# A change to a kernel

A Trainium2 kernel in Tile. Each change is traced through the code before it is run; then its result is given, and at the end why.

## The inputs

From the reference program:

~~~python
D_MODEL = 1024
BATCH = 1
SEQ = 512
DEPTH = 1
CTX_LEN = 256
GRID_W = 64
CHUNK = 128
RET_HEADS = 4
RET_DK = 256
RET_DV = 256
RET_W = RET_HEADS * RET_DK
ML_HEADS = 4
ML_DK = 256
ML_DV = 256
ML_W = ML_HEADS * ML_DK
CONV_W = 3
N_ML_GATES = 4 * ML_HEADS
N_GROUPS = 4
EXP_PER_GROUP = 8
N_EXPERTS = N_GROUPS * EXP_PER_GROUP
TOP_K = 2
D_EXPERT = 512
MOE_BLOCK = 128
DN_ALPHA = (2 * DEPTH) ** 0.25
DN_BETA = (8 * DEPTH) ** -0.25
ROPE_BASE = 10000.0
LN_EPS = 1e-5
NEG_INF = -1e30
IN_SIZES = [RET_W, RET_W, RET_W, RET_W, ML_W, ML_W, ML_W, ML_W, N_ML_GATES, D_MODEL, D_MODEL]
IN_COLS = int(sum(IN_SIZES))
IN_SPLITS = np.cumsum(IN_SIZES)[:-1].tolist()
kernel_name = "hybrid_retention_mlstm_hmoe_dit"
F32 = jnp.float32
_first_inputs = setup_inputs
_narrow_inputs = setup_inputs
~~~

The reference program's inputs, by name, type and shape:

~~~text
x: float32 [1, 512, 1024]
c: float32 [1, 1024]
ctx: float32 [1, 256, 1024]
c_ctx: float32 [1024]
w_ada: float32 [1, 1024, 6144]
b_ada: float32 [1, 6144]
w_in: float32 [1, 1024, 10256]
b_mgate: float32 [1, 16]
ml_conv_w: float32 [1, 3, 2048]
ml_conv_b: float32 [1, 2048]
ret_decay_logit: float32 [1, 2, 4]
w_ret_branch: float32 [1, 1024, 1024]
w_ml_branch: float32 [1, 1024, 1024]
w_out: float32 [1, 1024, 1024]
ln1_g: float32 [1, 1024]
ln1_b: float32 [1, 1024]
w_rg: float32 [1, 1024, 4]
b_rg: float32 [1, 4]
w_re: float32 [1, 1024, 32]
b_re: float32 [1, 32]
w_e1: float32 [1, 32, 1024, 512]
w_e3: float32 [1, 32, 1024, 512]
w_e2: float32 [1, 32, 512, 1024]
ln2_g: float32 [1, 1024]
ln2_b: float32 [1, 1024]
~~~

## The kernel

This version passes the check below. Parts that the changes do not touch are left out, as marked.

~~~python
from contextlib import ExitStack
import numpy as np
import concourse.bass as bass
import concourse.tile as tile
from concourse import mybir
from concourse.expressions import smin
F32 = mybir.dt.float32
F32R = mybir.dt.float32r
BF = mybir.dt.bfloat16
I32 = mybir.dt.int32
AF = mybir.ActivationFunctionType
OP = mybir.AluOpType
AX = mybir.AxisListType
PSUM = bass.MemoryType.PSUM
DRAM = bass.MemoryType.DRAM
P = 128
D = 1024
T = 512
TC = 256
NK = 8
# ... lines 21 to 27 stand in the diff
BIG = 1.0e30
COL = dict(rq=0, rk=1024, rv=2048, rg=3072, mq=4096, mk=5120, mv=6144, mo=7168, mg=8192, gr=8208, gm=9232)
def constants():
    f = np.float32
    p = np.arange(P)
    t = np.arange(T)
    freq = f(10000.0) ** (-np.arange(64, dtype=f) / f(64))
    pos = np.where((p < 64)[:, None], (t // 64)[None, :], (t % 64)[None, :]).astype(f)
    ang = (pos * freq[p % 64][:, None]).astype(f)
    trig = np.concatenate([np.cos(ang), np.sin(ang)], 1).astype(f)
    dist = ((np.arange(1408) - 256 - 384)[None, :] - p[:, None]).astype(f)
    dist = np.stack([np.maximum(dist[:, 256:], 0), np.minimum(dist[:, :1152], 0)])
    q = np.arange(P)
    no = f(-BIG)
    diag_f = np.where(q[None, :] >= p[:, None], f(0), no)
    diag_b = np.where(p[:, None] > q[None, :], f(0), no)
    zero = np.zeros((P, P), f)
    pen = np.concatenate([diag_f, zero, zero, diag_b], 1).astype(f)
    small = np.concatenate([
        np.eye(P, dtype=f),
        np.broadcast_to(np.arange(1, 65, dtype=f), (P, 64)),
        (p[:, None] < q[None, :]).astype(f),
        np.broadcast_to(np.arange(32, dtype=f) * 64, (P, 32)),
# ... lines 51 to 56 stand in the diff
    nc = tc.nc
    V, S, G, PE, SP = nc.vector, nc.scalar, nc.gpsimd, nc.tensor, nc.sync
    ES = ExitStack
    def dump(name, t):
        if dbg is not None and name in dbg:
# ... lines 62 to 64 left out
    root = ES()
    const = root.enter_context(tc.tile_pool(name="const", bufs=1))
    dram = root.enter_context(tc.tile_pool(name="dram", bufs=1, space=DRAM))
    tanh_d = [dram.tile([D, T], F32, name=f"tanh_d{g}") for g in range(2)]
    br_d = [dram.tile([D, T], F32, name=f"br_d{b}") for b in range(2)]
# ... lines 70 to 75 stand in the diff
    iota = small[:, 128:192]
    w_in = I["w_in"][0]
    def rsqrt(pool, var, shape, eps, scale=1.0, tag="rs", eng=None):
        e = eng or V
        v = pool.tile(shape, F32, tag=tag + "v", name="rs_v")
        e.tensor_scalar(v, var, eps, None, op0=OP.add)
        b = pool.tile(shape, I32, tag=tag + "b", name="rs_b")
        V.tensor_scalar(b, v.bitcast(I32), 1, None, op0=OP.logical_shift_right)
        y = pool.tile(shape, F32, tag=tag + "y", name="rs_y")
        V.tensor_scalar(y.bitcast(I32), b, -1, 0x5F3759DF, op0=OP.mult, op1=OP.add)
# ... lines 86 to 102 left out
        S.activation(e, e, AF.Exp, scale=-1.0)
        z = new("z")
        V.tensor_scalar(z, e, 2.0, None, op0=OP.add)
# ... lines 106 to 112 left out
        V.scalar_tensor_tensor(w, w, 1.0, z, op0=OP.add, op1=OP.mult)
        V.tensor_scalar(z, x, 0.0, None, op0=OP.min)
# ... lines 115 to 120 left out
    up = us.enter_context(tc.tile_pool(name="u", bufs=1, side="right"))
    u_lat = [up.tile([P, NK, T], F32R, name=f"u_lat{s}") for s in range(2)]
# ... lines 123 to 129 left out
    neg = [modp.tile([8, T], F32, name=f"neg{d}") for d in range(2)]
# ... lines 131 to 134 left out
    lop = stg.enter_context(tc.tile_pool(name="lo", bufs=2))
    pj = stg.enter_context(tc.tile_pool(name="pj", bufs=2, space=PSUM))
    pq = ES()
    pac = pq.enter_context(tc.tile_pool(name="pac", bufs=4, space=PSUM))
    mod_step = fill_step = iter(())
# ... lines 140 to 145 stand in the diff
            yield
    def piece_raw(src):
        raw = rawp.tile([P, NK, 256], F32, tag="raw", name="raw")
        SP.dma_start(raw, src.rearrange("(j p) f -> p j f", p=P))
        return raw
    def piece_parts(raw, rot=False):
        hi = hip.tile([P, NK, 256], F32R, tag="hi", name="w_hi")
        lo = lop.tile([P, NK, 256], F32R, tag="lo", name="w_lo")
        for a in range(2):
# ... lines 155 to 159 left out
            S.activation(h_, r_, AF.Copy)
# ... lines 161 to 168 left out
    ahead = ready.append
# ... lines 170 to 174 left out
        PE.matmul(ps, lh, rh, start=first, stop=False)
        PE.matmul(ps, lh, rl, start=False, stop=False)
        PE.matmul(ps, ll, rh, start=False, stop=last)
    def rot_cols(b):
        return lambda a: a[:, b * P:(b + 1) * P]
    def feat(ps, w, sel, u, ks=range(NK)):
        for k in ks:
            mm3(ps, (sel(w[0][:, k, :]), sel(w[1][:, k, :])), (u[0][:, k, :], u[1][:, k, :]), k == 0, k == NK - 1)
    def tok(ps, w, u, i):
# ... lines 184 to 189 left out
    sps = st.enter_context(tc.tile_pool(name="sps", bufs=1, space=PSUM))
# ... lines 191 to 194 left out
    SP.dma_start(crow[0:8, :], I["c"][0].rearrange("(j p) -> j p", p=P))
    SP.dma_start(crow[8:16, :], I["c_ctx"].rearrange("(j p) -> j p", p=P))
    xt = {}
    def row_load(i, src):
        t = sw.tile([P, 2, D], F32, tag="xt", name="xt")
        SP.dma_start(t, src.rearrange("(i p) d -> p i d", p=P))
        xt[i], xt[i + 1] = t[:, 0, :], t[:, 1, :]
    row_load(2, I["x"][0, 0:256])
    row_load(4, I["x"][0, 256:512])
    wada, brow, raws = {}, {}, []
    for n in (0, 2, 1, 3):
        wada[n] = sw.tile([P, NK, 512], F32, tag="wada", name="wada", bufs=3)
        SP.dma_start(wada[n], I["w_ada"][0, :, n * 512:(n + 1) * 512].rearrange("(j p) f -> p j f", p=P))
        brow[n] = sw.tile([1, 512], F32, tag="brow", name="brow", bufs=3)
        SP.dma_start(brow[n], I["b_ada"][0:1, n * 512:(n + 1) * 512])
        if n == 2:
            raws = [piece_raw(columns(a, 0)) for a in ("rq", "rk")]
    row_load(0, I["ctx"][0])
    lg0 = modp.tile([P, 8], F32, name="lg0")
    SP.dma_start(lg0, I["ret_decay_logit"][0].rearrange("(o a) b -> o (a b)", o=1).to_broadcast([P, 8]))
# ... lines 215 to 233 left out
    def row_turn(tiles):
        a, b = tiles[0], tiles[1] + 1
        for j in range(0, NK, 2):
            px = pj.tile([P, 2, 2, P], F32, tag="pj", name="px")
            for jj in range(2):
                for i in range(2):
                    PE.transpose(px[:, jj, i, :], xt[tiles[i]][:, (j + jj) * P:(j + jj + 1) * P], ident)
            S.activation(xn[:, j:j + 2, a * P:b * P], px.rearrange("p j i t -> p j (i t)"), AF.Copy)
    def modulation(n):
# ... lines 243 to 249 left out
        S.activation(part, pm, AF.Copy)
        pt = sps.tile([P, 512], F32, tag="pt", name="pt")
        for k in range(4):
            PE.transpose(pt[:, k * P:(k + 1) * P], part[:, k * P:(k + 1) * P], ident)
        V.tensor_reduce(mod[:, 4 * n:4 * n + 4, :], pt.rearrange("p (t g r) -> p t r g", t=4, g=4)[:, :, 0:2, :],
                        axis=AX.X, op=OP.add)
        if n >= 2:
            V.tensor_scalar(scp[:, 4 * n - 8:4 * n - 4, :], mod[:, 4 * n:4 * n + 4, :], 1.0, None, op0=OP.add)
    def modulated(v, js):
        dst, lo, hi = ((u_lat, 256, 768), (u_ctx, 0, 256))[v]
        rest = []
        for j in js:
            uu = sw.tile([P, hi - lo], F32, tag=f"uu{v}", name="uu")
            V.tensor_scalar(uu, xn[:, j, lo:hi], scp[:, j, v:v + 1], mod[:, j, v:v + 1], op0=OP.mult, op1=OP.add)
            S.activation(dst[0][:, j, :], uu, AF.Copy)
            rest.append(lambda j=j, uu=uu: V.tensor_sub(dst[1][:, j, :], uu, f32(dst[0][:, j, :])))
            if len(rest) > 1:
                rest.pop(0)()
        rest.pop()()
    first = [[pac.tile([P, T], F32, tag="acc", name="ps_q") for b in range(2)] for a in range(2)]
    EN = mybir.EngineType
    with tc.manual_schedule(engines={EN.PE, EN.DVE, EN.Activation}):
        pc = sps.tile([P, 512], F32, tag="pt", name="pc")[:, 0:16]
        PE.transpose(pc, crow, ident[0:16, 0:16])
        S.activation(csg, pc, AF.Tanh, scale=0.5)
        V.scalar_tensor_tensor(csg, csg, 1.0, pc, op0=OP.add, op1=OP.mult)
        V.tensor_scalar(cs, csg, 0.5, None, op0=OP.mult)
        for v in range(2):
            V.tensor_copy(cst.rearrange("p j (r v) -> p v j r", v=2)[:, v],
                          cs[:, 8 * v:8 * v + 8].rearrange("p (j o) -> p j o", o=1).to_broadcast([P, NK, 16]))
# ... lines 280 to 306 left out
    V.tensor_copy(lg, log_sigmoid(sp0, lg0, [P, 8], tag="lgs"))
# ... lines 308 to 453 left out
    def turn(branch, h, qh, hn, pool):
        pt = (pool or pj).tile([P, 2, 256], F32, tag="acc" if pool else "pj", name="ps_f")
# ... lines 456 to 462 left out
        ps = pst.tile([P, 256], F32, tag="ps_s", name="ps_s")
# ... lines 464 to 467 left out
    def mod_rows():
        mw = mrs.enter_context(tc.tile_pool(name="mw", bufs=2, side="right"))
        for n in range(4):
# ... lines 471 to 479 left out
            row = mw.tile([1, D], F32, tag="mrow", name="mrow_", bufs=1)
# ... lines 481 to 487 left out
    r2 = rt_s.enter_context(tc.tile_pool(name="r2", bufs=2, reuse_waits="tile"))
# ... lines 489 to 505 left out
    def rotate(dst, off, w, pss=()):
# ... lines 507 to 512 left out
        t1 = r2.tile([P, 2, T], F32, tag="rt1", name="rt1", bufs=1)
# ... lines 514 to 527 left out
        ps = pj.tile([P, 2, TC], F32, tag="pj", name="ps_k")
# ... lines 529 to 532 left out
    def ret_att(h, dec, gate):
# ... lines 534 to 536 left out
        def front(n):
            qh, kt = units[n]
# ... lines 539 to 551 left out
        for n, (qh, kt) in enumerate(units):
# ... lines 553 to 598 left out
        S.activation(y, ps, AF.Identity, bias=cw[:, f, 3:4], scale=cw[:, f, 1:2])
# ... lines 600 to 602 left out
        S.activation(t, y, AF.Tanh, scale=(1.0 if f < 8 else 16.0))
        V.scalar_tensor_tensor(y, t, 1.0, y, op0=OP.add, op1=OP.mult)
# ... lines 605 to 631 left out
    def ml_att(h, nm, gate):
# ... lines 633 to 645 left out
        def front(n):
            qh, kt = units[n]
            ps = scores(kt, qh)
            res = []
            for d in range(2):
# ... lines 651 to 655 left out
                col = aT[:, kt, 4 * d + h:4 * d + h + 1]
# ... lines 657 to 674 left out
        for n, (qh, kt) in enumerate(units):
# ... lines 676 to 680 left out
            if kt == 0:
                acc = [[pac.tile([P, 258], F32, tag="acc", name="acc") for s in range(2)] for d in range(2)]
            res = pend.pop(n)
            for d in range(2):
                if res[d] is None:
                    continue
                hl, lo, hi = res[d]
                for s in range(2):
# ... lines 689 to 691 left out
                    last = kt == 2 + 2 * qh + s if d == 0 else kt == 5
                    PE.matmul(acc[d][s], hl[0][:, sl], v[0][:, kt, :], start=(kt == 0), stop=False)
                    PE.matmul(acc[d][s], hl[0][:, sl], v[1][:, kt, :], start=False, stop=False)
                    PE.matmul(acc[d][s], hl[1][:, sl], v[0][:, kt, :], start=False, stop=last)
            if kt == 5:
                hs = []
                for s in range(2):
# ... lines 699 to 707 left out
                    S.activation(hh, acc[0][s][:, 0:256], AF.Copy, scale=rd[:, 0:1])
                    V.scalar_tensor_tensor(hh, acc[1][s][:, 0:256], rd[:, 1:2], hh, op0=OP.mult, op1=OP.add)
                    hs.append(hh)
                finish(1, h, qh, hs, gate, EPS, False)
    b2 = ES()
    def branch_in(pool, brw, b):
        raw = brw.tile([P, NK, T], F32, tag="brw", name="brw")
        for j in range(0, NK, 2):
            SP.dma_start(raw[:, j:j + 2, :], br_d[b][j * P:(j + 2) * P, :].rearrange("(j p) t -> p j t", p=P))
        hl = [pool.tile([P, NK, T], F32R, name=f"b{b}{s}") for s in range(2)]
# ... lines 718 to 720 left out
    for h in range(H):
# ... lines 722 to 724 left out
        def fill(h=h, gate=gate):
# ... lines 726 to 730 left out
            w = piece(I["w_ret_branch"][0, :, 0:256])
# ... lines 732 to 736 left out
            for c in range(2):
                yield
                tg = att.tile([P, T], F32, tag="tg", name="tg")
                SP.dma_start(tg, tanh_d[0][c * P:(c + 1) * P, :])
                ps = pj.tile([P, T], F32, tag="pj", name="ps_b")
# ... lines 742 to 744 left out
        nxt = ready.pop()
# ... lines 746 to 749 left out
    if dbg is not None and "br0" in dbg:
# ... lines 751 to 755 left out
    y1 += [y1p.tile([P, T], F32, name=f"y1{f}") for f in range(2, NK)]
    tgp = b1.enter_context(tc.tile_pool(name="tgp", bufs=2))
    mpool = b1.enter_context(tc.tile_pool(name="mpool", bufs=1))
    def branch(b, hl, wname):
        for n in range(0 if b else 1, 4):
            w = piece(I[wname][0, :, 256 * n:256 * n + 256])
            if b == 1:
                w_out(n)
            for c in range(2):
                f = 2 * n + c
                tg = tgp.tile([P, T], F32, tag="tg", name="tg")
                SP.dma_start(tg, tanh_d[b][f * P:(f + 1) * P, :])
                ps = pj.tile([P, T], F32, tag="pj", name="ps_b")
# ... lines 769 to 782 left out
    yp = rights.enter_context(tc.tile_pool(name="yp", bufs=1, side="right"))
    y, wo = [], []
    for g in range(2):
        y.append([yp.tile([P, NK, 256], F32R, name=f"y{g}{s}") for s in range(2)])
        wo.append([yp.tile([P, NK, 512], F32R, name=f"wo{g}{s}") for s in range(2)])
    wp = ES()
    g1p = wp.enter_context(tc.tile_pool(name="g1p", bufs=1, side="right"))
    def w_out(n):
        c = slice(256 * n, 256 * n + 256)
        raw = rawp.tile([P, NK, 256], F32, tag="raw", name="raw")
        SP.dma_start(raw, I["w_out"][0, :, c].rearrange("(j p) f -> p j f", p=P))
        g1 = g1p.tile([P, 256], F32, tag="g1", name="g1")
        SP.dma_start(g1, mod_d[0, c].rearrange("(o d) -> o d", o=1).to_broadcast([P, 256]))
        S.activation(g1, g1, AF.Copy, scale=0.5)
        G.tensor_mul(raw, raw, g1.rearrange("p (o f) -> p o f", o=1).to_broadcast([P, NK, 256]))
        for k_ in range(0, NK, 2):
            split(wo[n // 2], raw[:, k_:k_ + 2, :], lambda a: a[:, k_:k_ + 2, 256 * (n % 2):256 * (n % 2) + 256])
    branch(1, mhl, "w_ml_branch")
    b1.close()
    fp.close()
# ... lines 803 to 810 stand in the diff
        slots.extend((pool, f"w{len(slots) + i}") for i in range(n))
    pieces = [(e, m) for e in range(NE) for m in range(3)]
    W = {}
    loads = []
    def load(n):
# ... lines 816 to 818 left out
        pool, tag = slots[n % sum(RING)]
        if m < 2:
            t = pool.tile([P, NK, FE], F32, tag=tag, name=f"w{m}")
            src = I[("w_e1", "w_e3")[m]][0, e].rearrange("(p j) f -> p j f", j=NK)
        else:
            t = pool.tile([P, 4, D], F32, tag=tag, name="w2")
            src = I["w_e2"][0, e].rearrange("(j p) f -> p j f", p=P)
        loads.append(SP.dma_start(t, src))
        if n >= 10:
            tc.add_manual_dep(loads[n].ins, loads[n - 3].ins.name,
                              mybir.DependencyInfo(mybir.DependencyClass.Sync, mybir.DependencyReason.DATA),
                              reason="few loads under way, so that a store never queues behind many")
        W.setdefault(e, []).append(t)
    ring_slots(RING[0], "left", root)
    po = ES()
    gps = root.enter_context(tc.tile_pool(name="gps", bufs=1, space=PSUM))
# ... lines 835 to 840 stand in the diff
        SP.dma_start(t, src.rearrange("(o d) -> o d", o=1).to_broadcast([P, D]))
        return t
    l1g = rows(xp, "l1g", I["ln1_g"][0])
    l1b = rows(xp, "l1b", I["ln1_b"][0])
    xrs = [xp.tile([P, D], F32, name=f"xr{i}") for i in range(4)]
    wr = bc.tile([P, NK, 36], F32, name="wr")
    SP.dma_start(wr[:, :, 0:4], I["w_rg"][0].rearrange("(p j) e -> p j e", j=NK))
    SP.dma_start(wr[:, :, 4:36], I["w_re"][0].rearrange("(p j) e -> p j e", j=NK))
    rb = bc.tile([P, 36], F32, name="rb")
    SP.dma_start(rb[:, 0:4], I["b_rg"][0:1, :].to_broadcast([P, 4]))
    SP.dma_start(rb[:, 4:36], I["b_re"][0:1, :].to_broadcast([P, 32]))
    rc = bc.tile([P, 192], F32, name="rc")
    SP.dma_start(rc, I["small"][:, 192:384])
    down = rc[:, 160:192]
    big = bc.tile([P, 4], F32, name="big")
    V.memset(big, -BIG)
    tri = bc.tile([P, P], BF, name="tri")
    V.tensor_copy(tri, rc[:, 0:128])
# ... lines 859 to 873 stand in the diff
        r = bc.tile([P, D], F32, name=name)
        V.tensor_copy(r.rearrange("p (j q) -> p q j", j=NK), t.rearrange("p (q j) -> p q j", j=NK))
        return r
    sh2 = permuted("sh2", mod_d[1])
    sc2 = permuted("sc2", mod_d[2])
    V.tensor_scalar(sc2, sc2, 1.0, None, op0=OP.add)
    def rsqrt1(var, eps):
        v = p2.tile([P, 1], F32, tag="rnv", name="rs_v")
        V.tensor_scalar(v, var, eps, None, op0=OP.add)
        yield
        y = p2.tile([P, 1], F32, tag="rny", name="rs_y", bufs=4)
        V.tensor_scalar(y.bitcast(I32), v.bitcast(I32), -0.5, 0x5F3759DF, op0=OP.mult, op1=OP.add)
# ... lines 886 to 902 left out
        live = dict(enumerate(gens))
# ... lines 904 to 917 left out
    onesf = bc.tile([P, P], F32, name="onesf2")
    V.memset(onesf, 1.0)
    fr = bc.tile([P, 4, NK], F32, name="fr")
    for a, src in enumerate((I["ln1_g"][0], I["ln1_b"][0], mod_d[1], mod_d[2])):
        SP.dma_start(fr[:, a, :], src.rearrange("(p j) -> p j", j=NK))
    V.tensor_scalar(fr[:, 3, :], fr[:, 3, :], 1.0, None, op0=OP.add)
    def each(a, js):
        return fr[:, a, js].rearrange("p (j o) -> p j o", o=1).to_broadcast([P, 4, 36])
    pc = pr.tile([P, 144], F32, tag="ps_l", name="ps_c")
    for hf in range(2):
        js = slice(4 * hf, 4 * hf + 4)
        R = p2.tile([P, D], F32, tag="up", name="R")[:, 0:576].rearrange("p (j a e) -> p j a e", j=4, a=4)
        G.tensor_mul(R[:, :, 3, :], wr[:, js, :], each(2, js))
        G.tensor_mul(R[:, :, 2, :], wr[:, js, :], each(3, js))
        G.tensor_mul(R[:, :, 0, :], R[:, :, 2, :], each(1, js))
        G.tensor_mul(wr[:, js, :], R[:, :, 2, :], each(0, js))
# ... lines 934 to 937 left out
    C = bc.tile([P, 4, 36], F32, name="C")
    V.tensor_copy(C.rearrange("p a e -> p (a e)"), pc)
    V.tensor_add(C[:, 3, :], C[:, 3, :], rb)
    def over(a, t, n):
        return a.rearrange("p (t o) -> p t o", o=1).to_broadcast([P, t, n])
    def first_max(src, nt, n, tag):
        m = p2.tile([P, 2], F32, tag="m" + tag, name="m")[:, 0:nt]
        V.reduce_max(m, src, axis=AX.X)
        yield
        c = p2.tile([P, 2, n], F32, tag="c" + tag, name="c", bufs=1)[:, 0:nt]
        for t in range(nt):
            V.scalar_tensor_tensor(c[:, t, :], src[:, t, :], m[:, t:t + 1], down[:, 0:n], op0=OP.is_equal, op1=OP.mult)
        yield
        mx = p2.tile([P, 2], F32, tag="mx" + tag, name="mx")[:, 0:nt]
        V.reduce_max(mx, c, axis=AX.X)
        yield
        return m, c, mx
    def route(i, nt, lt):
        ts = slice(i, i + nt)
# ... lines 957 to 962 left out
        le = p2.tile([P, 2, NE], F32, tag="le", name="le", bufs=1)[:, 0:nt]
        V.tensor_add(le.rearrange("p t (g e) -> p t g e", g=4), lt[:, :, 4:36].rearrange("p t (g e) -> p t g e", g=4),
                     out_[:, 0:nt].rearrange("p t (g o) -> p t g o", o=1).to_broadcast([P, nt, 4, 8]))
        yield
        Ef = Ea[:, ts]
        m1, c, mx = yield from first_max(le, nt, NE, "1")
        V.tensor_tensor(Ef[:, :, 0, :], c, over(mx, nt, NE), op=OP.is_equal)
# ... lines 970 to 972 left out
        m2_, c, mx = yield from first_max(le, nt, NE, "2")
        V.tensor_tensor(Ef[:, :, 1, :], c, over(mx, nt, NE), op=OP.is_equal)
        yield
        V.tensor_add(Eb[:, ts, :], Ef[:, :, 0, :], Ef[:, :, 1, :])
        ps = pr.tile([P, 2, NE], F32, tag="ps_r", name="ps_r")[:, 0:nt]
# ... lines 978 to 982 left out
        def ranked():
            V.scalar_tensor_tensor(rm[:, ts, :], ps, 1.0, Eb[:, ts, :], op0=OP.add, op1=OP.mult)
            rr = p2.tile([P, 2, 2, NE], F32, tag="rr", name="rr", bufs=1)[:, 0:nt]
            yield
            V.tensor_mul(rr, Ef, ps.rearrange("p t (o e) -> p t o e", o=1).to_broadcast([P, nt, 2, NE]))
            yield
            V.tensor_reduce(rank[:, ts, :], rr, axis=AX.X, op=OP.add)
        def weights():
# ... lines 991 to 998 left out
            V.reduce_sum(sm, ex, axis=AX.X)
# ... lines 1000 to 1004 left out
            V.tensor_scalar(wk[:, ts, 0], sm, 1.0 / ALPHA, None, op0=OP.mult)
            yield
            V.tensor_mul(wk[:, ts, 1], wk[:, ts, 0], ed)
        return counted, ranked, weights
    for i in range(4):
        SP.dma_start(xrs[i], I["x"][0, i * P:(i + 1) * P, :])
    for n in range(RING[0]):
        load(n)
    def affine(z, st, dst, gain, bias, by=lambda a: a):
        mv, rs = st
        V.scalar_tensor_tensor(by(dst), z, mv[:, 0:1], by(gain), op0=OP.subtract, op1=OP.mult)
        V.scalar_tensor_tensor(dst, dst, rs, bias, op0=OP.mult, op1=OP.add)
    def affine_a(z, st, dst, gain, bias, by=lambda a: a, eng=G):
        mv, rs = st
        nb = p2.tile([P, 1], F32, tag="nb", name="nb")
        V.scalar_tensor_tensor(nb, mv[:, 0:1], -1.0, rs, op0=OP.mult, op1=OP.mult)
# ... lines 1021 to 1037 stand in the diff
            pso[i, c] = gps.tile([P, 512], F32, tag=f"g{2 * i % 4 + c}", name="ps_o")
        for kt in ks:
            mm3(pso[i, c], [a[:, kt, i % 2 * P:i % 2 * P + P] for a in y[i // 2]], [a[:, kt, :] for a in wo[c]],
                kt == 0, kt == NK - 1)
    def residual(i, c):
# ... lines 1043 to 1045 left out
        z = xrs[i]
# ... lines 1047 to 1050 left out
    def turn(i):
        zj = xrs[i].rearrange("p (q j) -> p j q", j=NK)
        for b in range(2):
            ps = pr.tile([P, 512], F32, tag="ps_t", name="ps_t", bufs=2)
            for j in range(4):
                PE.transpose(ps[:, j * P:(j + 1) * P], zj[:, 4 * b + j, :], ident)
            ZT[i, b] = ps
    def row_logits(i, b):
        zT = p2.tile([P, 4, P], F32, tag="zT", name="zT", bufs=1)
        S.activation(zT, ZT[i, b], AF.Copy)
# ... lines 1061 to 1064 left out
    def norm1(i):
        affine(xrs[i], ONE[i], xrs[i], l1g, l1b)
        BN[i] = bn_of(xrs[i], "2")
    def norm1_steps(i):
        mv, rs = ONE[i]
        z = xrs[i]
        V.scalar_tensor_tensor(z, z, mv[:, 0:1], l1g, op0=OP.subtract, op1=OP.mult)
        yield
        V.scalar_tensor_tensor(z, z, rs, l1b, op0=OP.mult, op1=OP.add)
        yield
        BN[i] = bn_of(z, "2")
    def keep(i):
        S.dma_start(x1_d[i * P:(i + 1) * P, :], xrs[i])
# ... lines 1078 to 1088 left out
    def new_up(i):
        UP[i] = p2.tile([P, D], F32, tag="up", name="up")
    def norm2(i, fn, js=slice(0, NK), **kw):
        c = slice(js.start * P, js.stop * P)
        fn(xrs[i].rearrange("p (q j) -> p q j", j=NK)[:, :, js], TWO[i], UP[i][:, c], sc2[:, c], sh2[:, c],
           lambda a: a.rearrange("p (j q) -> p q j", q=P), **kw)
# ... lines 1095 to 1109 stand in the diff
        def last_half(i):
            yield from residual(i, 1)
            yield from first_norm(i)
        def second(i):
            TWO[i] = yield from aggregate(BN[i])
# ... lines 1115 to 1128 left out
        keep(0)
# ... lines 1130 to 1137 left out
        part_1(0, G)
# ... lines 1139 to 1142 left out
        keep(1)
        part_2(0, G)
# ... lines 1145 to 1159 left out
        part_1(1, G)
# ... lines 1161 to 1163 left out
        keep(2)
        cnt0()
        part_2(1, G)
# ... lines 1167 to 1174 left out
        run(residual(3, 1))
        turn(3)
        row_logits(3, 0)
        row_logits(3, 1)
        run(first_norm(3), second(2), logits(2, lt2[:, 0, :]), wts0())
# ... lines 1180 to 1188 stand in the diff
            yield from second(3)
            yield from logits_a(3)
            yield
            yield from logits_b(3, lt3[:, 0, :])
        (cnt2, rank2, wts2), *_ = run(route(2, 1, lt2), last_norm())
# ... lines 1194 to 1205 stand in the diff
        cnt3()
# ... lines 1207 to 1215 stand in the diff
    for b in range(4):
        PE.matmul(cp, ones, Eb[:, b, :], start=(b == 0), stop=(b == 3))
    cnt = moec.tile([P, NE], I32, name="cnt")
    V.tensor_copy(cnt, cp)
    nblk = moec.tile([P, NE], I32, name="nblk")
    V.tensor_scalar(nblk, cnt, 31, None, op0=OP.add)
    V.tensor_scalar(nblk, nblk, 5, None, op0=OP.logical_shift_right)
    wp.close()
    rights.close()
    ring_slots(RING[1], "right", root)
    po.close()
    mo = ES()
    ring_slots(RING[2], "left", mo)
    mr = mo.enter_context(tc.tile_pool(name="mr", bufs=2, side="right", reuse_waits="tile"))
    mb = mo.enter_context(tc.tile_pool(name="mb", bufs=2, reuse_waits="tile"))
    m1p = mo.enter_context(tc.tile_pool(name="m1p", bufs=1, reuse_waits="tile"))
    hps = mo.enter_context(tc.tile_pool(name="hps", bufs=2, space=PSUM))
# ... lines 1233 to 1257 stand in the diff
            tc.declare_no_dep(o.ins, q_.ins, reason="each slot has its own rows")
# ... lines 1259 to 1266 stand in the diff
        return t
    def turned(h):
        pt = tps.tile([P, 512], F32, tag="tp", name="ps_ht")[:, 0:P].rearrange("p (c s) -> p c s", c=2)
        for c in range(2):
            PE.transpose(pt[:, c, :], h[:, c * P:(c + 1) * P], ident[0:64, 0:64])
# ... lines 1272 to 1282 stand in the diff
    def output_q(h, w2, yq):
        hT = turned(h)
        py = yps.tile([P, 512], F32, tag="py", name="ps_y")
        for kt in range(4):
            for a in range(4):
# ... lines 1288 to 1342 stand in the diff
        nil = m1p.tile([P, NE], F32, tag="nil", name="nil")
# ... lines 1344 to 1351 stand in the diff
        for a, src in enumerate((eoff, obase)):
            V.tensor_mul(rr, E8, src.rearrange("p (o e) -> p o e", o=1).to_broadcast([P, 8, NE]))
            V.reduce_sum(sel[:, a, :], rr, axis=AX.X)
        r8 = rank.rearrange("p i k -> p (i k)")
        V.scalar_tensor_tensor(sel[:, 1, :], sel[:, 1, :], -64.0, sel[:, 0, :], op0=OP.add, op1=OP.subtract)
        V.tensor_scalar(sel[:, 2, :], r8, 63.5, None, op0=OP.is_gt)
# ... lines 1358 to 1363 stand in the diff
            n = nb
# ... lines 1365 to 1388 stand in the diff
    def slot(n, name):
        pool, tag = slots[n % sum(RING)]
        return pool.tile([P, 4, D], F32, tag=tag, name=name)
    x1 = slot(96, "x1")
    SP.dma_start(x1, x1_d.rearrange("(i p) d -> p i d", p=P))
    l2 = slot(97, "l2")
    for a, name in enumerate(("ln2_g", "ln2_b")):
        SP.dma_start(l2[:, a, :], I[name][0:1, :].to_broadcast([P, D]))
    ys = [slot(98 + k, "ys") for k in range(2)]
    p2 = mb
    dg = l2[:, 2, :].rearrange("p (a q) -> p a q", q=P)
    for i in range(4):
        for k in range(2):
            V.tensor_scalar(dg[:, 2 * i + k, :], ident, wk[:, i, k:k + 1], None, op0=OP.mult)
    for i in range(4):
        for k in range(2):
            G.indirect_dma_start(out=ys[k][:, i, :], out_offset=None, in_=y_d,
                                 in_offset=bass.IndirectOffsetOnAxis(ap=yrow[:, i, k:k + 1], axis=0),
                                 bounds_check=64 * NE + 1535, oob_is_err=False)
    zs = []
    for i in range(4):
        banks = ((gps, "g0"), (gps, "g1")), ((gps, "g2"), (gps, "g3")), ((hps, "ph"), (hps, "ph")), ((yps, "py"), (tps, "tp"))
        zs.append([pool.tile([P, 512], F32, tag=tag, name="ps_z") for pool, tag in banks[i]])
        for c, ps in enumerate(zs[i]):
            PE.matmul(ps, ident, x1[:, i, 512 * c:512 * c + 512], start=True, stop=False)
    def total(i):
# ... lines 1415 to 1417 left out
        if i == 0:
            for c, ps in enumerate(zs[i]):
                h = slice(512 * c, 512 * c + 512)
                V.scalar_tensor_tensor(x1[:, i, h], ys[1][:, i, h], wk[:, i, 1:2], ps, op0=OP.mult, op1=OP.add)
            zs[i] = [x1[:, i, 0:512], x1[:, i, 512:1024]]
        bn = p2.tile([P, 2, 6], F32, tag="bn", name="bn")
        for c, ps in enumerate(zs[i]):
# ... lines 1425 to 1427 left out
        if i == 3:
            for c, ps in enumerate(zs[i]):
                h = slice(512 * c, 512 * c + 512)
                V.scalar_tensor_tensor(x1[:, i, h], ps, mv[:, 0:1], l2[:, 0, h], op0=OP.subtract, op1=OP.mult)
            for c in range(2):
                h = slice(512 * c, 512 * c + 512)
                V.scalar_tensor_tensor(x1[:, i, h], x1[:, i, h], rs, l2[:, 1, h], op0=OP.mult, op1=OP.add)
                SP.dma_start(out[i * P:(i + 1) * P, h], x1[:, i, h])
# ... lines 1436 to 1438 left out
        for c, ps in enumerate(zs[i]):
            S.activation(x1[:, i, 512 * c:512 * c + 512], ps, AF.Identity, bias=nb, scale=rs)
    def finish_row(i):
        for c in range(2):
            h = slice(512 * c, 512 * c + 512)
            z = x1[:, i, h]
            V.tensor_mul(z, z, l2[:, 0, h])
            yield
            G.tensor_add(z, z, l2[:, 1, h])
# ... lines 1448 to 1454 left out
    root.close()
# ... lines 1456 to 1458 left out
def kernel(**inputs):
# ... lines 1460 to 1463 left out
    for name, a in [(n, inputs[n]) for n in _INS] + list(constants().items()):
        a = np.ascontiguousarray(a)
        arrays[f"in_{name}_dram"] = a
        aps[name] = nc.dram_tensor(f"in_{name}_dram", a.shape, mybir.dt.from_np(a.dtype), kind="ExternalInput").ap()
    out = nc.dram_tensor("out_0_dram", (T, D), F32, kind="ExternalOutput").ap()
# ... lines 1469 to 1471 left out
    return np.asarray(r.results[0]["out_0_dram"]).reshape(1, T, D)
~~~

## The check

Each version is built for the chip and then run in the instruction-level simulator with its race detector on. The run must end, and the outputs must be finite and agree with the reference within bounds. A version can fail by a data race, a semaphore race, a deadlock, NaN or inf, wrong values, a read of memory that it has not written, or a refusal by the build. The simulator fills memory that was never written with NaN and refuses most reads of bytes that still belong to an earlier tile. Tile gives a tile its slot at its first write; tiles of one tag take their slots in the order in which the code first writes them, while other ready work may be reordered; a deadlock over slots is found when the kernel is built.

## Change 1, to the kernel above

~~~diff
--- before.py
+++ after.py
@@ -21,7 +21,8 @@
 H = 4
 NE = 32
 FE = 512
-RING = (2, 6, 2)
+RING = (2, 6, 3)
+NC = 112
 YB = 2
 ALPHA = 2.0 ** 0.25
 EPS = 1e-5
@@ -51,6 +52,8 @@
         np.broadcast_to(np.arange(32, 0, -1, dtype=f), (P, 32)),
         (p[:, None] <= q[None, :]).astype(f),
         (p[:, None] >= q[None, :]).astype(f),
+        (4 * (128 * np.arange(4)[None, :] + p[:, None])).astype(f),
+        (p[:, None] // 32).astype(f),
     ], 1).astype(f)
     return {"trig": trig, "dist": dist, "pen": pen, "small": np.ascontiguousarray(small)}
 def build(tc, I, out, dbg=None):
@@ -70,6 +73,8 @@
     mod_d = dram.tile([4, D], F32, name="mod_d")
     x1_d = dram.tile([T, D], F32, name="x1_d")
     y_d = dram.tile([NE * 64 + 1536, D], F32, name="y_d")
+    u_d = dram.tile([4 * T, 256], F32, name="u_d")
+    inv_d = dram.tile([32 * NC, 1], I32, name="inv_d")
     small = const.tile([P, 192], F32, name="small")
     SP.dma_start(small, I["small"][:, 0:192])
     ident = small[:, 0:128]
@@ -140,6 +145,7 @@
     def y_fill():
         plain = modp.tile([P, P], F32, name="plain")
         V.tensor_scalar(plain, aT[:, 0, 0:1].to_broadcast([P, P]), 0.0, 0.0, op0=OP.min, op1=OP.max)
+        SP.dma_start(inv_d.rearrange("(s c) o -> s (c o)", c=NC), plain[0:32, 0:NC].bitcast(I32))
         for a in range(28):
             SP.dma_start(y_d[P * a:P * a + P, :].rearrange("p (a f) -> p a f", f=P),
                          plain.rearrange("p (o f) -> p o f", o=1).to_broadcast([P, NK, P]))
@@ -803,8 +809,6 @@
     stg.close()
     pa.close()
     moec = root.enter_context(tc.tile_pool(name="moec", bufs=1))
-    u2p = root.enter_context(tc.tile_pool(name="u2p", bufs=1))
-    u2 = [u2p.tile([P, 4, D], BF, name=f"u2{s}") for s in range(3)]
     slots = []
     def ring_slots(n, side, stack):
         pool = stack.enter_context(tc.tile_pool(name=f"ring{len(slots)}", bufs=1, side=side, reuse_waits="tile"))
@@ -835,6 +839,7 @@
     pr = po.enter_context(tc.tile_pool(name="pr", bufs=1, space=PSUM))
     xp = po.enter_context(tc.tile_pool(name="xp", bufs=1))
     bc = po.enter_context(tc.tile_pool(name="bc", bufs=1))
+    u2 = [bc.tile([P, 4, D], BF, name=f"u2{s}") for s in range(3)]
     p2 = po.enter_context(tc.tile_pool(name="p2", bufs=2))
     def rows(pool, name, src):
         t = pool.tile([P, D], F32, name=name)
@@ -859,15 +864,19 @@
     ones = bc.tile([P, P], BF, name="ones")
     V.memset(ones, 1.0)
     Eb = bc.tile([P, 4, NE], BF, name="Eb")
-    rm = moec.tile([P, 4, NE], F32, name="rm")
+    rm = bc.tile([P, 4, NE], F32, name="rm")
     wk = moec.tile([P, 4, 2], F32, name="wk")
     rank = moec.tile([P, 4, 2], F32, name="rank")
     yrow = moec.tile([P, 4, 2], I32, name="yrow")
     Ea = moec.tile([P, 4, 2, NE], F32, name="Ea")
     obase = moec.tile([P, NE], F32, name="obase")
-    orow = moec.tile([P, NE], I32, name="orow")
+    ocol = moec.tile([P, NE], I32, name="ocol")
     eoff = moec.tile([P, NE], F32, name="eoff")
     SP.dma_start(eoff, I["small"][:, 320:352])
+    own = moec.tile([P, 5], F32, name="own")
+    SP.dma_start(own, I["small"][:, 640:645])
+    owni = moec.tile([P, 5], I32, name="owni")
+    V.tensor_copy(owni, own)
     def permuted(name, src):
         t = p2.tile([P, D], F32, tag="up", name="rw")
         SP.dma_start(t, src.rearrange("(o d) -> o d", o=1).to_broadcast([P, D]))
@@ -1021,17 +1030,14 @@
         S.activation(by(dst), z, AF.Identity, bias=nb, scale=rs)
         G.tensor_mul(dst, dst, gain)
         eng.tensor_add(dst, dst, bias)
-    def xg_banks(GN, n):
-        ts = [gps.tile([P, NK // n, GN, 64], F32, tag=f"g{a}", name="xg") for a in range(n)]
-        return ts
     def one_hot(sg, i, e, GN):
         V.tensor_tensor(sg, iota[:, 0:64].rearrange("p (o s) -> p o s", o=1).to_broadcast([P, GN, 64]),
                         rm[:, i, e:e + GN].rearrange("p (e o) -> p e o", o=1).to_broadcast([P, GN, 64]), op=OP.is_equal)
     def gather_of(xg, sg, i):
         for j in range(NK):
             for s_ in range(3):
-                PE.matmul(xg[j // 4][:, j % 4], u2[s_][:, i, j * P:(j + 1) * P], sg,
-                          start=(i == 0 and s_ == 0 and j % 4 == 0), stop=(i == 3 and s_ == 2 and j % 4 == 3))
+                PE.matmul(xg[j // 2][:, j % 2], u2[s_][:, i, j * P:(j + 1) * P], sg,
+                          start=(i == 0 and s_ == 0 and j % 2 == 0), stop=(i == 3 and s_ == 2 and j % 2 == 1))
     BN, ONE, TWO, LT, UP, LP, ZT, pso = {}, {}, {}, {}, {}, {}, {}, {}
     def product(i, c, ks):
         if ks[0] == 0:
@@ -1095,15 +1101,16 @@
     def part_1(i, eng, js=slice(0, NK)):
         c = slice(js.start * P, js.stop * P)
         S.activation(u2[0][:, i, c], UP[i][:, c], AF.Copy)
-        eng.tensor_sub(UP[i][:, c], UP[i][:, c], u2[0][:, i, c])
+        S.dma_start(u_d[4 * P * i:4 * P * i + 4 * P, :].rearrange("(p a) f -> p (a f)", a=4)[:, c], UP[i][:, c])
+        eng.tensor_sub(xrs[i][:, c], UP[i][:, c], u2[0][:, i, c])
     def part_2(i, eng, js=slice(0, NK)):
         c = slice(js.start * P, js.stop * P)
-        S.activation(u2[1][:, i, c], UP[i][:, c], AF.Copy)
-        eng.tensor_sub(u2[2][:, i, c], UP[i][:, c], u2[1][:, i, c])
+        S.activation(u2[1][:, i, c], xrs[i][:, c], AF.Copy)
+        eng.tensor_sub(u2[2][:, i, c], xrs[i][:, c], u2[1][:, i, c])
     lt01 = p2.tile([P, 2, 36], F32, tag="lt", name="lt")
     lt2 = p2.tile([P, 1, 36], F32, tag="lt1", name="lt1")
     lt3 = p2.tile([P, 1, 36], F32, tag="lt1", name="lt1")
-    sg0 = bc.tile([P, 4, 2, 64], BF, name="sg0")
+    sg0 = bc.tile([P, 4, 4, 64], BF, name="sg0")
     with tc.manual_schedule(engines={EN.PE, EN.DVE, EN.Activation, EN.Pool}):
         def first_norm(i):
             ONE[i] = yield from aggregate(BN[i])
@@ -1180,9 +1187,9 @@
         new_up(2)
         norm2(2, affine_a)
         part_1(2, G)
-        xg = xg_banks(2, 2)
+        xg = [gps.tile([P, 2, 4, 64], F32, tag=f"g{a}", name="xg") for a in range(4)]
         for b in range(2):
-            one_hot(sg0[:, b], b, 0, 2)
+            one_hot(sg0[:, b], b, 0, 4)
         gather_of(xg, sg0[:, 0], 0)
         def last_norm():
             yield from norm1_steps(3)
@@ -1194,12 +1201,13 @@
         cnt2()
         gather_of(xg, sg0[:, 1], 1)
         part_2(2, G)
+        keep(3)
         new_up(3)
         lo, hi = slice(0, 5), slice(5, 8)
         norm2(3, affine_a, hi)
         norm2(3, affine, lo)
         run(rank2())
-        one_hot(sg0[:, 2], 2, 0, 2)
+        one_hot(sg0[:, 2], 2, 0, 4)
         gather_of(xg, sg0[:, 2], 2)
         part_1(3, V, lo)
         (cnt3, rank3, wts3), = run(route(3, 1, lt3))
@@ -1207,9 +1215,8 @@
         part_2(3, V, lo)
         part_1(3, G, hi)
         part_2(3, G, hi)
-        keep(3)
         run(rank3())
-        one_hot(sg0[:, 3], 3, 0, 2)
+        one_hot(sg0[:, 3], 3, 0, 4)
         gather_of(xg, sg0[:, 3], 3)
         run(wts2(), wts3())
     cp = pr.tile([P, 512], F32, tag="ps_t", name="ps_c", bufs=2)[:, 0:NE]
@@ -1233,25 +1240,25 @@
     tps = mo.enter_context(tc.tile_pool(name="tps", bufs=1, space=PSUM))
     yps = mo.enter_context(tc.tile_pool(name="yps", bufs=1, space=PSUM))
     g2q = m1p.tile([P, 256], F32, name="g2q")
-    rme = m1p.tile([P, 4, 2], F32, name="rme")
     scat = []
-    def gather(e, GN):
-        sg = m1p.tile([P, 4, 4, 64], BF, tag="sg", name="sg")[:, :, 0:GN]
-        for i in range(4):
-            one_hot(sg[:, i], i, e, GN)
-        xg = xg_banks(GN, 4 if GN == 4 else 2)
-        step = NK // len(xg)
-        for j in range(NK):
-            for i in range(4):
-                for s_ in range(3):
-                    PE.matmul(xg[j // step][:, j % step], u2[s_][:, i, j * P:(j + 1) * P], sg[:, i],
-                              start=(i == 0 and s_ == 0), stop=(i == 3 and s_ == 2))
-        return xg
-    def slots_in(xg, n, GN):
-        xT = mb.tile([P, NK, 64], F32, tag="xT", name="xT")
-        step = 4 if GN == 2 else 2
-        for j in range(0, NK, step):
-            V.tensor_copy(xT[:, j:j + step, :], xg[j // step][:, :, n, :])
+    def slots_of():
+        return mb.tile([P, 2, 4, 32], F32, tag="xT", name="xT", bufs=3)
+    def slots_in(n, b):
+        xT = slots_of()
+        for a in range(4):
+            V.tensor_copy(xT[:, :, a, :], xg[a][:, :, n, 32 * b:32 * b + 32])
+        return xT
+    def fetch(at, tag, bufs):
+        xr = mr.tile([P, 256], F32, tag=tag, name="xr", bufs=bufs)
+        G.indirect_dma_start(out=xr, out_offset=None, in_=u_d, in_offset=bass.IndirectOffsetOnAxis(ap=at, axis=0),
+                             bounds_check=4 * T - 1, oob_is_err=False)
+        return xr
+    def facing(xr, pool, tag):
+        pt = pool.tile([P, 512], F32, tag=tag, name="ps_x")[:, 0:256].rearrange("p (c q) -> p c q", c=2)
+        for c in range(2):
+            PE.transpose(pt[:, c, :], xr[:, c * P:(c + 1) * P], ident)
+        xT = slots_of()
+        V.tensor_copy(xT.rearrange("p c a s -> p c (a s)"), pt)
         return xT
     def stored(o):
         for q_ in scat:
@@ -1259,8 +1266,7 @@
         scat.append(o)
     def gated(tag):
         return mr.tile([64, 256], F32, tag=tag, name=tag, bufs=1)
-    def swiglu(ps, t=None):
-        t = gated("t") if t is None else t
+    def swiglu(ps, t):
         S.activation(t, ps[0:64, 0:256], AF.Tanh, scale=0.5)
         V.scalar_tensor_tensor(t, t, 1.0, ps[0:64, 0:256], op0=OP.add, op1=OP.mult)
         V.scalar_tensor_tensor(t, t, 0.5, ps[64:128, 0:256], op0=OP.mult, op1=OP.mult)
@@ -1272,11 +1278,11 @@
         hT = mb.tile([P, 2, 64], F32, tag="hT", name="hT", bufs=4)
         S.activation(hT, pt, AF.Copy)
         return hT
-    def hidden_q(x, w, b=0, t=None):
+    def hidden_q(x, w, t):
         ps = hps.tile([P, 512], F32, tag="ph", name="ps_h")
         for kt in range(NK):
             for a in range(4):
-                PE.matmul(ps[32 * a:32 * a + 32, 0:256], x[:, kt, 32 * b:32 * b + 32],
+                PE.matmul(ps[32 * a:32 * a + 32, 0:256], x[:, kt % 2, kt // 2, :],
                           w[a // 2][:, kt, 256 * (a % 2):256 * (a % 2) + 256],
                           start=(kt == 0), stop=(kt == NK - 1))
         return swiglu(ps, t)
@@ -1288,55 +1294,35 @@
                 PE.matmul(py[32 * a:32 * a + 32, 0:256], hT[:, kt % 2, 32 * (kt // 2):32 * (kt // 2) + 32],
                           w2[:, kt, 256 * a:256 * a + 256], start=(kt == 0), stop=(kt == 3))
         V.tensor_mul(yq, py[:, 0:256], g2q)
-    def more(b, xT):
-        sb = m1p.tile([P, 4, 64], BF, tag="sb", name="osb")
-        V.tensor_tensor(sb, iota[:, 0:64].rearrange("p (o s) -> p o s", o=1).to_broadcast([P, 4, 64]),
-                        rme[:, :, b:b + 1].to_broadcast([P, 4, 64]), op=OP.is_equal)
-        ps = hps.tile([P, 512], F32, tag="ph", name="ps_or").rearrange("p (j s) -> p j s", j=NK)
-        for j in range(NK):
-            for i in range(4):
-                for s_ in range(3):
-                    PE.matmul(ps[:, j], u2[s_][:, i, j * P:(j + 1) * P], sb[:, i],
-                              start=(i == 0 and s_ == 0), stop=(i == 3 and s_ == 2))
-        S.copy(xT[:, 0:4], ps[:, 0:4])
-        V.tensor_copy(xT[:, 4:8], ps[:, 4:8])
-    def several(e, w, n, xT, yq):
-        for b in range(2):
-            V.tensor_scalar(rme[:, :, b:b + 1], rm[:, :, e:e + 1], -64.0 * (b + 1), None, op0=OP.add)
-        base = nc.values_load(orow[0:1, e:e + 1], min_val=64 * NE, max_val=64 * NE + 1024)
-        def some(b, row):
-            y = yq[:, b, :]
-            output_q(hidden_q(xT, w, b), w[2], y)
+    def several(e, w, n, yq):
+        base = nc.values_load(ocol[0:1, e:e + 1], min_val=2 * NE, max_val=2 * NE + 32)
+        def some(col):
+            ix = mr.tile([P, 1], I32, tag="ix", name="ix", bufs=2)
+            G.tensor_copy(ix, inv[:, bass.ds(col, 1)])
+            x = facing(fetch(ix, "xr2", 2), tps, "tp")
+            output_q(hidden_q(x, w, gated("t")), w[2], yq)
             for a in range(4):
-                stored(G.dma_start(y_d[bass.ds(row, 32), 256 * a:256 * a + 256], y[32 * a:32 * a + 32, :]))
+                stored(G.dma_start(y_d[bass.ds(col * 32, 32), 256 * a:256 * a + 256], yq[32 * a:32 * a + 32, :]))
         tc.mark_branch_hint_location(f"more{e}d", smin(n >> 2, 1), engines={EN.PE})
-        more(0, xT)
-        some(0, base)
+        some(base)
         with tc.If(n > 3, label=f"more{e}d"):
-            some(1, base + 32)
+            some(base + 1)
             with tc.If(n > 4):
-                more(1, xT)
-                some(0, base + 64)
+                some(base + 2)
                 with tc.If(n > 5):
-                    some(1, base + 96)
+                    some(base + 3)
                     with tc.If(n > 6):
-                        V.tensor_scalar(rme, rme, -64.0, None, op0=OP.add)
-                        with tc.For_i(6, n, 2) as i:
-                            V.tensor_scalar(rme, rme, -64.0, None, op0=OP.add)
-                            more(0, xT)
-                            for b in range(2):
-                                some(b, base + i * 32 - 64 + 32 * b)
+                        with tc.For_i(6, n) as i:
+                            some(base + i - 2)
     issue = ES()
     issue.enter_context(tc.manual_schedule(engines={EN.SP}))
     for n in range(RING[0], sum(RING)):
         load(n)
     for b in range(4):
         SP.dma_start(g2q[32 * b:32 * b + 32, :], mod_d[3, 256 * b:256 * b + 256].rearrange("(o d) -> o d", o=1).to_broadcast([32, 256]))
-    groups = {0: 2, 2: 2, **{e: 4 for e in range(4, NE, 4)}}
-    start, GN = 0, 2
     nb = nc.values_load(nblk[0:1, 0:1], min_val=0, max_val=16)
     with tc.manual_schedule(engines={EN.DVE}):
-        xnext = slots_in(xg, 0, 2)
+        xnext = slots_in(0, 0)
         ov = m1p.tile([P, NE], F32, tag="ov", name="ov")
         V.tensor_scalar(ov, nblk, -2.0, 0.0, op0=OP.add, op1=OP.max)
         V.scalar_tensor_tensor(ov, ov, 0.5, ov, op0=OP.is_gt, op1=OP.add)
@@ -1344,8 +1330,8 @@
         V.memset(nil, 0.0)
         V.tensor_tensor_scan(obase, ov, nil, 0.0, op0=OP.add, op1=OP.add)
         V.tensor_sub(obase, obase, ov)
+        V.tensor_scalar(ocol, obase, 2.0 * NE, None, op0=OP.add)
         V.tensor_scalar(obase, obase, 32.0, 64.0 * NE, op0=OP.mult, op1=OP.add)
-        V.tensor_copy(orow, obase)
         sel = m1p.tile([P, 3, 8], F32, name="sel")
         rr = mr.tile([P, 8, NE], F32, tag="yq", name="rr", bufs=1)
         E8 = Ea.rearrange("p i k e -> p (i k) e")
@@ -1358,6 +1344,25 @@
         V.tensor_mul(sel[:, 1, :], sel[:, 1, :], sel[:, 2, :])
         V.tensor_add(sel[:, 0, :], sel[:, 0, :], sel[:, 1, :])
         V.tensor_add(yrow.rearrange("p i k -> p (i k)"), sel[:, 0, :], r8)
+        rb8 = m1p.tile([P, 8], I32, name="rb8")
+        V.tensor_copy(rb8, r8)
+        V.tensor_scalar(rb8, rb8, 5, None, op0=OP.logical_shift_right)
+        V.tensor_scalar(sel[:, 0, :], sel[:, 0, :], 1.0 / 32, None, op0=OP.mult)
+        V.scalar_tensor_tensor(sel[:, 0, :], r8, float(NC), sel[:, 0, :], op0=OP.mult, op1=OP.add)
+        pos = m1p.tile([P, 8], I32, name="pos")
+        V.scalar_tensor_tensor(pos, rb8, 1.0 - 32 * NC, sel[:, 0, :], op0=OP.mult, op1=OP.add)
+    tok = []
+    for n in range(8):
+        q_ = G.indirect_dma_start(out=inv_d, out_offset=bass.IndirectOffsetOnAxis(ap=pos[:, n:n + 1], axis=0),
+                                  in_=owni[:, n // 2:n // 2 + 1], in_offset=None, bounds_check=32 * NC - 1, oob_is_err=False)
+        for o in tok:
+            tc.declare_no_dep(q_.ins, o.ins, reason="each assignment has its own slot")
+        tok.append(q_)
+    inv = m1p.tile([P, NC], I32, name="inv")
+    for a in range(4):
+        G.dma_start(inv[32 * a:32 * a + 32, :], inv_d.rearrange("(s c) o -> s (c o)", c=NC))
+    V.tensor_tensor(inv, inv, owni[:, 4:5].to_broadcast([P, NC]), op=OP.add)
+    xr = {e: fetch(inv[:, 2 * e:2 * e + 1], "xr", 2) for e in (4, 5)}
     with tc.manual_schedule(engines={EN.PE}):
         for e in range(NE):
             w = W.pop(e)
@@ -1365,24 +1370,25 @@
             if e + 1 < NE:
                 nb = nc.values_load(nblk[0:1, e + 1:e + 2], min_val=0, max_val=16)
             yt = mr.tile([P, 512], F32, tag="yt", name="yt", bufs=YB)
-            yq = mr.tile([P, 2, 256], F32, tag="yq", name="yq", bufs=1)
+            yq = mr.tile([P, 256], F32, tag="yq", name="yq", bufs=1)
             xT = xnext
             tc.mark_branch_hint_location(f"more{e}a", smin(n >> 1, 1), engines={EN.PE})
-            t0 = hidden_q(xT, w, 0, gated("t0"))
-            if e + 1 in groups:
-                start = e + 1
-                GN = groups[start]
-                xg = gather(start, GN)
+            t0 = hidden_q(xT, w, gated("t0"))
+            if e + 1 < 4:
+                xnext = slots_in(e + 1, 0)
+            elif e + 1 < NE:
+                xnext = facing(xr.pop(e + 1), *((tps, "tp") if e == 3 else (gps, f"g{e % 4}")))
+                if e + 3 < NE:
+                    xr[e + 3] = fetch(inv[:, 2 * e + 6:2 * e + 7], "xr", 2)
             output_q(t0, w[2], yt[:, 0:256])
             stored(S.dma_start(y_d[e * 64:e * 64 + 32, :].rearrange("s (a f) -> a s f", a=4), yt[:, 0:256]))
-            if e + 1 < NE:
-                xnext = slots_in(xg, e + 1 - start, GN)
             with tc.If(n >= 2, label=f"more{e}a"):
                 tc.mark_branch_hint_location(f"more{e}c", smin(n // 3, 1), engines={EN.PE})
-                output_q(hidden_q(xT, w, 1, gated("t1")), w[2], yt[:, 256:512])
+                x1 = slots_in(e, 1) if e < 4 else facing(fetch(inv[:, 2 * e + 1:2 * e + 2], "xr1", 1), tps, "tp")
+                output_q(hidden_q(x1, w, gated("t1")), w[2], yt[:, 256:512])
                 stored(S.dma_start(y_d[e * 64 + 32:e * 64 + 64, :].rearrange("s (a f) -> a s f", a=4), yt[:, 256:512]))
                 with tc.If(n > 2, label=f"more{e}c"):
-                    several(e, w, n, xT, yq)
+                    several(e, w, n, yq)
             for m in range(3):
                 load(3 * e + m + sum(RING))
     issue.close()
~~~

### Trace

1. Hunks in order.
   - `RING = (2, 6, 3)`, `NC = 112`: eleven ring slots.
   - `small` gains 4+1 columns.
   - DRAM `u_d` [2048,256] and `inv_d` [3584,1].
   - `y_fill` also clears `inv_d`.
   - `u2` and `rm` move into `bc`; `orow` becomes `ocol`; new `own`, `owni`.
   - `xg_banks` goes; `gather_of` uses two j per bank.
   - `part_1` stores `UP` to `u_d` and puts the remainder in `xrs`; `part_2` reads `xrs`.
   - `sg0` is widened to four experts; `xg` takes g0..g3; `keep(3)` moves up.
   - `gather` and `more` go; `slots_in`, `fetch`, `facing` and a rewritten `several` arrive; xT gets `bufs=3`.
   - `pos`, eight scatters, `inv`, and the expert loop.

2. Constants. The widths of `small` are 128+64+128+32+32+128+128 = 640, so `I["small"][:, 640:645]` is exactly the new five columns. `owni[p,i]` = 4(128i+p), four times the token; `owni[p,4]` = p//32. `y_d` has 2048+1536 = 3584 = 32·112 rows, so NC is its number of 32-row blocks.

3. Does `pos` hit the right cell? At `V.tensor_add(yrow..., sel[:, 0, :], r8)` the row is base + rank, with base 64e for rank < 64, or obase−64. `rb8` = rank>>5. Then pos = 112·rank + base/32 + rb8·(1−3584) = 112·(rank mod 32) + (base/32 + rb8). Rank 70, expert 3, obase 2048: base 1984, rb8 2, result 112·6 + 64. The cell is s=6, column 64, and `ocol` = 0 + 64. The largest product, 511·112, is exact in fp32. `sel[:, 0, :]` is scaled only after `yrow` is formed, under manual DVE order.

4. Column bounds. Overflow reserves nblk−1 blocks for nblk ≥ 3. Fifteen experts of 65 tokens give 30, and the 49 assignments left add one more, so the base stays under the declared `2 * NE + 32`. The last loop trip is i=15 at most: 96+13 = 109 < 112. Rows end at 109·32+32 = 3520 ≤ 3584. `For_i(6, n)` starts at base+4, after the four explicit blocks 0..3. It omits the step argument; whether a default exists is not shown.

5. Unfilled cells: what index do they hold? `plain` is clamped by min 0 then max 0, so its bits are zero for ordinary inputs. `plain[0:32, 0:NC].bitcast(I32)` writes all 32·112 cells. After `V.tensor_tensor(inv, inv, owni[:, 4:5]...)` they are 0..3, legal `u_d` rows, so `fetch` fills its whole tile with finite numbers. Those `y_d` rows are not selected by any `yrow`.

6. Scatters. n = 2i+k matches `p i k -> p (i k)`, and `owni[:, n // 2]` is the token of i. Positions are distinct, since rank and expert are. `declare_no_dep` removes edges among the eight, in the argument order of `stored`. Is the clear ordered before scatter 2? Scatter 1 still needs the clear, and no `declare_no_dep` names the clear's DMA for the other seven. Does the later `inv` load wait for all eight? No `declare_no_dep` touches the load, so its read dependencies stay. The history kept for eight unordered indirect writers, and whether the race detector takes real addresses, are not printed. This remains the weak point; the actual cells do not overlap.

7. `u_d` layout. `"(p a) f -> p (a f)"` with a=4 puts UP columns 256a..256a+255 of token t in row 4t+a. UP column 128j+q is feature 8q+j, so quarter a is j = 2a, 2a+1. Partition 32a+s of `inv` holds 4t+a, hence `fetch` delivers quarter a of slot s. `facing` transposes column block c into pt[q, c, 32a+s], giving xT[q,c,a,s] with j = 2a+c. `x[:, kt % 2, kt // 2, :]` reads just that. Weights loaded as `(p j) f -> p j f` agree.

8. Direct path for e<4. Each `xg[a]` is 2·4·64·4 = 2048 bytes, one bank. In `gather_of`, i=0, j=0, s_=0 carries start; j=1 does not, and finds its columns' bits clear, so it overwrites. The Trainium skill's PSUM page gives this as the idiom for disjoint columns in one bank. Later i accumulate with no further start. i=3, s_=2, j%2==1 stops. `slots_in` copies [P,2,32] from `xg[a][:, :, n, 32b:]`, the same (c,a) form.

9. Banks. `xg` now takes g2 and g3, last held by `pso[3, c]`. `run(residual(3, 1))` precedes the allocation. Later, `facing` uses tps at e=3, because `slots_in(3, 1)` still comes in that If; g0 is first rewritten at e=4, after every `xg` read. Pools gps 4, hps 2, tps 1, yps 1 make eight.

10. Does overwriting `xrs` lose x1? `keep(0)` and `keep(1)` are printed before `part_1(0, G)` and `part_1(1, G)`; `keep(2)` before `part_1(2, G)`; the moved `keep(3)` follows `last_norm` and precedes `part_1(3, V, lo)`. Both `norm2(3, ...)` halves read `xrs[3]` before that too. `turn(3)` is earlier still. Tile tracks the DMA read against the overwrite.

11. UP life. The `u_d` store on the Activation queue reads UP, so the "up" slot frees after it; `part_2` no longer needs UP. No cycle: nothing before that store waits on the next UP. Gather reads `u_d` as a whole DRAM tile, ordered by Tile after all the stores.

12. Tags in the expert loop. xr has two slots: 4 and 5 fetched first; at e=3 `facing` consumes 4, then 6 is fetched; at e=28, 31; then none. xT at e: current, next, x1; the several tile takes the slot of the current one, whose last reader `hidden_q` is earlier in PE order. tp alternates `facing` and `turned`, each evacuated by DVE or ScalarE. yq is reused per block; Tile orders the store's read before the next write. No cyclic wait appears.

13. Ring. 96 mod 11 = 8, then 9, 10, 0 for x1, l2, ys: four distinct tags, whose shapes are equal in bytes. `load(10)` depends on load 7, already issued.

14. Space. In the po phase `u2` merely changes pool; `sg0` adds 1 KiB plus small tiles. Afterwards 24 KiB of `u2`, `sg` and `sb` go against a 16 KiB slot and about 5 KiB of fetch tiles. The total cannot be formed.

15. Legality. Pool copies `ix` from SBUF and touches no PSUM; indirect DMA is issued from Pool, as the Trainium skill's DMA page requires. `facing`'s copy has one PSUM input. Integer adds stay far below 2^24. The name `tok` is rebound after the projection helper's stage has closed.

16. Weighing. Index arithmetic, layout, banks and slot reuse all close. The riskiest access is the `inv` load behind eight mutually unordered scatters; it closes on `G.dma_start(inv[32 * a:32 * a + 32, :], inv_d...)` keeping its own dependencies and on distinct `pos`. A pass is the likelier outcome, with a reported race on those scatters next.

Verdict before the run: it passes the check (chance of passing: 73 in 100).

### Result

The version deadlocked.

~~~text
DeadlockException: Deadlock detected!
Tile xT_10254 (needed by I-10248, BassTileConditionalBlock from kernel.py::1385) is waiting for a slot of tag 'xT' (without tag= or offset=, a tile's tag is its name) of pool 'mb' (bufs=3); only 1 of that tag's slots is held (by xT_10219), but this control-flow block can't start until as many are free as its body uses.
Tile xr_11952 (needed by I-11955, InstDMACopy from kernel.py::1253) is waiting for a slot of tag 'xr' (without tag= or offset=, a tile's tag is its name) of pool 'mr' (bufs=2); all of that tag's slots are held by xr_10151, xr_10155.
If the tiles on a line above must be live at the same time, raise bufs= for their tag or give some of them another tag.
  line 1475, in kernel: with tile.TileContext(nc, schedule_with_timeline_sim=True) as tc:
~~~

## Trying a fix

The first line says that the conditional block needs `xT_10254` and cannot start although only `xT_10219` holds one of the three `xT` slots. The held tile is most likely `xnext`: at e=0 `slots_in(e + 1, 0)` writes it before the If, and only the next expert's `hidden_q`, behind the block in PE order, releases it. The body names `x1` and then one tile per `some`, six in all, so it evidently asks for all three slots while two are free. The shared tag in `slots_of` set this off. The second line follows: `xr_10151` and `xr_10155` await `facing` beyond the stuck block. A repair can keep body tiles off the tag that `xnext` holds. Raising `bufs` alone may raise the body's demand too. `xr1` and `xr2` are already separate.

~~~diff
--- before.py
+++ after.py
@@ -1242,8 +1242,8 @@
     g2q = m1p.tile([P, 256], F32, name="g2q")
     scat = []
-    def slots_of():
-        return mb.tile([P, 2, 4, 32], F32, tag="xT", name="xT", bufs=3)
+    def slots_of(b):
+        return mb.tile([P, 2, 4, 32], F32, tag=f"xT{b}", name="xT", bufs=2 - b)
     def slots_in(n, b):
-        xT = slots_of()
+        xT = slots_of(b)
         for a in range(4):
             V.tensor_copy(xT[:, :, a, :], xg[a][:, :, n, 32 * b:32 * b + 32])
@@ -1254,9 +1254,9 @@
                              bounds_check=4 * T - 1, oob_is_err=False)
         return xr
-    def facing(xr, pool, tag):
+    def facing(xr, pool, tag, b=0):
         pt = pool.tile([P, 512], F32, tag=tag, name="ps_x")[:, 0:256].rearrange("p (c q) -> p c q", c=2)
         for c in range(2):
             PE.transpose(pt[:, c, :], xr[:, c * P:(c + 1) * P], ident)
-        xT = slots_of()
+        xT = slots_of(b)
         V.tensor_copy(xT.rearrange("p c a s -> p c (a s)"), pt)
         return xT
@@ -1300,5 +1300,5 @@
             ix = mr.tile([P, 1], I32, tag="ix", name="ix", bufs=2)
             G.tensor_copy(ix, inv[:, bass.ds(col, 1)])
-            x = facing(fetch(ix, "xr2", 2), tps, "tp")
+            x = facing(fetch(ix, "xr2", 2), tps, "tp", 1)
             output_q(hidden_q(x, w, gated("t")), w[2], yq)
             for a in range(4):
@@ -1385,5 +1385,5 @@
             with tc.If(n >= 2, label=f"more{e}a"):
                 tc.mark_branch_hint_location(f"more{e}c", smin(n // 3, 1), engines={EN.PE})
-                x1 = slots_in(e, 1) if e < 4 else facing(fetch(inv[:, 2 * e + 1:2 * e + 2], "xr1", 1), tps, "tp")
+                x1 = slots_in(e, 1) if e < 4 else facing(fetch(inv[:, 2 * e + 1:2 * e + 2], "xr1", 1), tps, "tp", 1)
                 output_q(hidden_q(x1, w, gated("t1")), w[2], yt[:, 256:512])
                 stored(S.dma_start(y_d[e * 64 + 32:e * 64 + 64, :].rearrange("s (a f) -> a s f", a=4), yt[:, 256:512]))
~~~

`xT0` has two slots, for the current and the next expert, and no conditional body takes from it. `xT1` has one slot, used only inside bodies, where each tile's last reader, `hidden_q`, comes before the next tile. The total stays three slots of 1 KiB, so space is unchanged. Data flow is unchanged too. The remaining risk is a fault that the deadlock hid, chiefly a race over the eight scatters and `inv`, or a second slot wait. Chance of passing: 77 in 100.

The patched version passed the check.

The run confirms that separate tags for body tiles and for `xnext` cure the fault, and every lookup and fetch of the change stays. It does not prove the body's slot count or the holder's identity, nor does it test a larger `bufs` alone; the patched version was not run on a chip. Given up is slot overlap: inside the body each xT tile must wait for the previous one's last read. No other place needs mending.

## Why change 1 failed

The deciding rule comes from the message: a control-flow block starts only when each tag has as many free slots as its whole body uses, at most the tag's `bufs` and not counting slots that the block's own tiles already hold, so a tile like `xnext`, which is released only after the block, must leave that many free. Before the change xT was allocated before the loop and in it, always outside the If; `more(b, xT)` refilled an existing tile, so the body asked for no xT slot.

On a chip. The build stops while the instructions are being ordered, so no program exists and nothing reaches a chip.

The trace in hindsight. Step 12 went wrong: "the several tile takes the slot of the current one", ending "No cyclic wait appears". It handed out slots inside the If one by one as readers finished, although Tile schedules an If's contents as a discrete unit. Listing the xT allocations under `tc.If(n >= 2, ...)` beside the live `xnext` on the same tag would have shown the risk; the message states the rule and prints no count for the body.

Step 16 repeated the error of step 12 when it counted slot reuse among the things that "all close". It ranked a race on the scatters next; the patched version keeps those scatters unchanged and was not refused for them. The index arithmetic of steps 3, 4 and 7 and the ring count of step 13 recount correctly.

To carry over. When a change adds tile allocations inside a Tile If block, count the slots of each tag that the whole body uses, nested blocks included, and check that they fit beside every tile of that tag that stays live across the block. Body tiles that take turns on a tag of their own need not have a slot each: the patched body names six `xT1` tiles and has one slot for them.
